# A change to a kernel

A Trainium2 kernel in raw Bass. Each change is traced through the code before it is run; then its result is given, and at the end why.

## The inputs

From the reference program:

~~~python
D_MODEL = 1024
BATCH = 1
SEQ = 512
DEPTH = 1
CHUNK = 64
N_META = 16
PAD = CHUNK - N_META
A_KDIM = 128
A_HEADS = D_MODEL // A_KDIM
A_FDIM = A_HEADS * A_KDIM
A_WIDTH = D_MODEL // 2
A_VDIM = A_WIDTH // A_HEADS
POOL_WINDOWS = (2, 4, 8, 16)
B_GROUPS = 4
B_WIDTH = D_MODEL // 2
B_GDIM = B_WIDTH // B_GROUPS
N_BRANCH = 2
SPLITS = (A_FDIM, 2 * A_FDIM, 2 * A_FDIM + A_WIDTH, 2 * A_FDIM + 2 * A_WIDTH,
          2 * A_FDIM + 2 * A_WIDTH + B_WIDTH, 2 * A_FDIM + 2 * A_WIDTH + B_WIDTH + D_MODEL)
IN_COLS = 2 * A_FDIM + 2 * A_WIDTH + B_WIDTH + N_BRANCH * D_MODEL
D_FF = ((8 * D_MODEL // 3 + 127) // 128) * 128
CONV_W = 3
EPS = 1e-6
BLOCK_Q = 128
RMS_EPS = 1e-6
MLA_HEADS = 16
MLA_Q_RANK = 256
MLA_KV_RANK = 128
MLA_NOPE_DIM = 64
MLA_ROPE_DIM = 32
MLA_V_DIM = 64
MLA_WIDTH = MLA_HEADS * MLA_V_DIM
MLA_SCALE = 1.0 / math.sqrt(MLA_NOPE_DIM + MLA_ROPE_DIM)
ROPE_THETA = 10000.0
FOX_HEADS = 16
FOX_HEAD_DIM = 64
FOX_WIDTH = FOX_HEADS * FOX_HEAD_DIM
def setup_inputs(seed=0):
    out = dict(first_inputs(seed))
    for name, value in second_inputs(seed + 1).items():
        if name != "x":
            out[name + "_2"] = value
    return out
def setup_inputs(seed=0):
    import zlib
    import numpy as np
    out = dict(_drawn_inputs(seed))
    spreads = {}
    factors = {'b_f': 8.0, 'conv_b': 7.901}
    for name, (base, spread) in spreads.items():
        noise = np.random.default_rng([zlib.crc32(name.encode()), seed]).standard_normal(out[name].shape)
        drawn = base * np.exp(spread * noise) if base else spread * noise
        out[name] = __import__('jax').numpy.asarray(drawn.astype(out[name].dtype))
    for name, factor in factors.items():
        out[name] = (out[name] * factor).astype(out[name].dtype)
    return out
~~~

## The kernel

This version passes the check below. Parts that the changes do not touch are left out, as marked.

~~~python
from contextlib import ExitStack
import numpy as np
import concourse.bass as bass
from concourse import mybir
F32 = mybir.dt.float32
F32R = mybir.dt.float32r
BF16 = mybir.dt.bfloat16
U8 = mybir.dt.uint8
ALU = mybir.AluOpType
ACT = mybir.ActivationFunctionType
AX = mybir.AxisListType
P = 128
D = 1024
KT = D // P
NM = 16
SEQ = 512
T = NM + SEQ
HALF = T // 2
EPS = 1e-6
A_HEADS = 8
A_VDIM = 64
D_FF = 2816
FT = D_FF // P
POOL_WINDOWS = (2, 4, 8, 16)
PADC = 16
CH = 128
NCH = SEQ // CH
LEVELS = 7
MASKC = 64 * (LEVELS + 1)
HEADS = 16
ROPE = 32
NOPE = 64
QW = NOPE + ROPE
DV = 64
QB = SEQ // P
MLA_SCALE = 1.0 / float(np.sqrt(QW))
FOX_SCALE = 1.0 / 8.0
NEG = -1.0e30
A_Q, A_F, A_V, A_OG, B_IN, G_A, G_B = 0, 1024, 2048, 2560, 3072, 3584, 4608
M_CQ, M_CKV, M_KPE, M_Z, X_Q, X_K, X_V, X_F, X_Z, H_A, H_B = (
    0, 256, 384, 416, 1440, 2464, 3488, 4512, 4528, 5552, 6576)
ROWS = {}
# ... lines 43 to 75 left out
    def __init__(self, unit, col, kt, x, k0, mode, slot, first, last, name):
        self.unit, self.col, self.kt, self.x, self.k0 = unit, col, kt, x, k0
        self.mode, self.slot, self.first, self.last, self.name = mode, slot, first, last, name
class Plan:
    def __init__(self):
        self.units = []
        self.pieces = []
        self.tile = {}
        self.unit_end = []
        self.uses = [0, 0]
        self.slot, self.before = [], []
        self.last, self.next_slot = {}, 0
    def unit(self, parts, kt, cols, own_place=False):
        self.units.append((parts, kt, cols))
        self.unit_end.append(0)
        self.before.append(self.last.get(self.next_slot))
        self.slot.append(self.next_slot)
        if own_place:
            self.before[-1] = None
        else:
            self.last[self.next_slot] = len(self.units) - 1
            self.next_slot = 1 - self.next_slot
        return len(self.units) - 1
    def piece(self, name, unit, col, kt, x, mode="full", slot=0, k0=0, first=True, last=True):
        if first:
            self.tile[name] = [slot, 0, self.uses[slot]]
            self.uses[slot] += 1
        self.pieces.append(Piece(unit, col, kt, x, k0, mode, slot, first, last, name))
        self.tile[name][1] = len(self.pieces)
        self.unit_end[unit] = len(self.pieces)
# ... lines 106 to 108 left out
    def two(names, w, col0, x, kt=KT, mode="full"):
        nonlocal n
        u = pl.unit([(w, 0, col0, 256, 0)], kt, 256)
        for i, name in enumerate(names):
            pl.piece(name, u, 128 * i, kt, x, mode, slot=n % 2)
            n += 1
    def pair(kind, col0, j):
        two([(kind, 2 * j), (kind, 2 * j + 1)], "w_in", col0 + 256 * j, "z")
    def gate(b, j):
        two([("g", b, 2 * j), ("g", b, 2 * j + 1)], "w_in", (G_B, G_A)[b] + 256 * j, "z")
    def branch(b, j):
        two([("y", b, 2 * j), ("y", b, 2 * j + 1)], ("w_branch_b", "w_branch_a")[b], 256 * j, ("ob", "oa")[b], kt=4)
# ... lines 121 to 213 left out
def build_program(nc: bass.Bass, a, out):
    pl = make_plan()
    NU = len(pl.units)
    ctx = ExitStack()
    with ctx:
        def at(name, shape, dt, offset):
            size = int(np.prod(shape[1:])) * {F32: 4, F32R: 4, BF16: 2, U8: 1}[dt]
            return nc.alloc_sbuf_tensor_at(name, shape, dt, offset=offset), offset + size
        def sem(name):
            return ctx.enter_context(nc.semaphore(name))
# ... lines 224 to 244 left out
        A = (o + 31) // 32 * 32
        B = A + KT * T * 4
        C = B + 2 * KT * T * 4
# ... lines 248 to 251 left out
        zlo, _ = at("zlo", [P, KT, T], F32R, e)
        xt, e = at("xt", [P, QB, D], F32, C)
        xm, e = at("xm", [NM, D], F32, e)
        prow, e = at("prow", [P, 2, P], F32, e)
        sq = [None, None]
        sq[0], e = at("sq0", [P, T], F32, e)
        sq[1], e = at("sq1", [P, T], F32, e)
        zt = [None, None]
        zt[0], e = at("zt0", [P, T], F32, e)
        zt[1], e = at("zt1", [P, T], F32, e)
        rb, e = at("rb", [P, T], F32, e)
        cstage, e = at("cstage", [P, P + HEADS + MASKC], F32, e)
        NORM_END = e
# ... lines 265 to 270 left out
        AVOFF = e
        e += 4 * T * 4
        E = [at(f"E{i}", [P, 2, T], F32, e + i * 2 * T * 4)[0] for i in range(2)]
# ... lines 274 to 284 left out
        GOFF = e
# ... lines 286 to 326 left out
        r2t, _ = at("r2t", [P, SEQ], F32, C + (2 * FT + 1) * SEQ * 4)
        htok, e = at("htok", [P, QB, D], F32, C)
        vtok, e = at("vtok", [P, 5, D], F32, e)
        YOFF = e
        Pm = [at(f"Pm{i}", [P, 1344], F32, e + i * 1344 * 4)[0] for i in range(2)]
        e += 2 * 1344 * 4
        PT = [at(f"PT{i}", [P, 14 * P], F32, e + i * 14 * P * 4)[0] for i in range(2)]
# ... lines 334 to 343 left out
        cqT, e = at("cqT", [P, 3, T], F32, e)
        nch, e = at("nch", [P, T], F32R, e)
        fgt, _ = at("fgt", [64, 2, T], F32, YOFF)
        assert e <= N0, (e, N0)
        yhi, e = at("yhi", [P, KT, SEQ], F32R, YOFF)
        ylo, e = at("ylo", [P, KT, SEQ], F32R, e)
        MIXOFF = e
        mix2, e = at("mix2", [P, KT, SEQ], F32, e)
        fq, e = at("fq", [P, 2, SEQ], F32, e)
        fk, e = at("fk", [P, 2, T], F32, e)
        assert e <= C + 95616, e - C
        mtok, _ = at("mtok", [P, QB, D], F32, C + 16384)
        fjunk, _ = at("fjunk", [P, 4, QB, 256], F32, YOFF)
        gpost, _ = at("gpost", [P, D], F32, C + 32768)
        PS = ctx.enter_context(nc.psum_tensor("PS", [P, 8, 512], F32))
        el = small[:, 0:8].rearrange("p (h c) -> p h c", h=2)
        lb, omlb, lbe, epst, fbias = small[:, 8:16], small[:, 16:24], small[:, 24:40], small[:, 40:41], small[:, 41:42]
        negmax, rowsum, rinv, ssum, lbt = small[:, 48:56], small[:, 56:64], small[:, 64:68], small[:, 72:76], small[:, 80:96]
        fsum, g12 = small[:, 96:112], small[:, 112:120]
        def col(name, k):
            r = ROWS[name][0]
            return prm[:, r + k:r + k + 1]
        w_landed = [sem(f"w_landed{i}") for i in range(2)]
        w_split = sem("w_split")
        pe_mark = sem("pe_mark")
        acc_free = [sem(f"acc_free{i}") for i in range(2)]
        act_step, dve_step = sem("act_step"), sem("dve_step")
        x_in, prm_in, const_in, late_in = sem("x_in"), sem("prm_in"), sem("const_in"), sem("late_in")
        const_ready, prm_turned, prm_ready = sem("const_ready"), sem("prm_turned"), sem("prm_ready")
        x_turned, h_copied = sem("x_turned"), sem("h_copied")
        lb_sub, lb_exp, lb_ready = sem("lb_sub"), sem("lb_exp"), sem("lb_ready")
        v_turned, v_copied = sem("v_turned"), sem("v_copied")
        f_ready, ln_ready, a_ready = sem("f_ready"), sem("ln_ready"), sem("a_ready")
        sub_ready, exp_ready, mul_ready = sem("sub_ready"), sem("exp_ready"), sem("mul_ready")
        qd_exp, qd_ready = sem("qd_exp"), sem("qd_ready")
        kd_turned, kdt_ready, upd_done, s_ready = sem("kd_turned"), sem("kdt_ready"), sem("upd_done"), sem("s_ready")
        sc_done, sc_copied, c0_copied = sem("sc_done"), sem("sc_copied"), sem("c0_copied")
        o_done, o_copied = sem("o_done"), sem("o_copied")
        pd_ready, obhi_ready = sem("pd_ready"), sem("obhi_ready")
        osq, ossd, orn, on_ready, oahi_ready, oa_ready = (sem("osq"), sem("ossd"), sem("orn"), sem("on_ready"),
                                                          sem("oahi_ready"), sem("oa_ready"))
        spilled, h_back = sem("spilled"), sem("h_back")
        mix_ready, mix2_ready = sem("mix_ready"), sem("mix2_ready")
        mixhi_ready, mixz_ready = sem("mixhi_ready"), sem("mixz_ready")
        c_ready, silu_ready, ghi_ready, g_ready = sem("c_ready"), sem("silu_ready"), sem("ghi_ready"), sem("g_ready")
        h1_ready, meta_turned, h1_meta = sem("h1_ready"), sem("meta_turned"), sem("h1_meta")
        ht_turned, ht_copied = sem("ht_turned"), sem("ht_copied")
        fl_ready, fl_abs, cum_ready, kr_ready = sem("fl_ready"), sem("fl_abs"), sem("cum_ready"), sem("kr_ready")
        xv_turned, xv_copied = sem("xv_turned"), sem("xv_copied")
        ysilu, ygt, yhi_r, y_ready = sem("ysilu"), sem("ygt"), sem("yhi_r"), sem("y_ready")
        fmixhi, fmix = sem("fmixhi"), sem("fmix")
        fin_sq, fin_sum, fin_rstd, fin_out, out_done = sem("fin_sq"), sem("fin_sum"), sem("fin_rstd"), sem("fin_out"), sem("out_done")
        class Norm:
            def __init__(self, name, src, K, n, width, sqb, ztb, rbb, gain, dst, lhs=None):
                self.src, self.K, self.n, self.width = src, K, n, width
                self.sqb, self.ztb, self.rbb, self.gain, self.dst = sqb, ztb, rbb, gain, dst
                self.lhs = lhs
                self.sq_ready, self.sq_used, self.added = sem(name + "_sq"), sem(name + "_sqd"), sem(name + "_add")
                self.summed = K == KT
                self.rb_ready, self.zt_ready = sem(name + "_rb"), sem(name + "_zt")
                self.zhi_ready, self.z_ready = sem(name + "_zhi"), sem(name + "_z")
# ... lines 405 to 418 left out
            def __init__(self, name):
                self.s_done, self.m_ready = sem(name + "s_done"), sem(name + "m_ready")
                self.p_exp, self.p_ready = sem(name + "p_exp"), sem(name + "p_ready")
                self.g_turned, self.pt_a, self.pt_v = sem(name + "g_turned"), sem(name + "pt_a"), sem(name + "pt_v")
                self.o_done, self.o_ready = sem(name + "o_done"), sem(name + "o_ready")
        mla, fox = Attn("mla_"), Attn("fox_")
        hspill = nc.dram_tensor("hspill", [P, KT * T], F32, kind="Internal").ap()
        def acc_full(name, rows=slice(0, P)):
            s = 2 * pl.tile[name][0]
            return PS[rows, s:s + 2, 0:HALF]
        def acc_real(name, rows=slice(0, P), n=SEQ):
            return PS[rows, 2 * pl.tile[name][0], 0:n]
        def halves(t):
            return t.rearrange("p (a b) -> p a b", a=2)
        def tile_done(eng, name):
            eng.wait_ge(pe_mark, pl.tile[name][1])
        def tile_free(ins, name):
            ins.then_inc(acc_free[pl.tile[name][0]], 1)
        def tile_freed(eng, name):
            slot, _, uses = pl.tile[name]
            eng.wait_ge(acc_free[slot], uses + 1)
        def chunk(c):
            return (0, NM) if c == 0 else (NM + CH * (c - 1), CH)
        order = [(("v", j), []) for j in range(4)] + [(n, []) for n in (("q", 0), ("q", 1), ("f", 0), ("f", 1))]
        qf_tiles = [[("q", 2 * p), ("q", 2 * p + 1), ("f", 2 * p), ("f", 2 * p + 1)] for p in range(4)]
# ... lines 444 to 446 left out
        for p, tiles in enumerate(beside):
            for i, n in enumerate(tiles):
                steps = [(p, i)]
                if i == 0 and p:
                    steps = [(p - 1, 9), (p, 0)]
                elif i == 7:
                    steps = [(p, 7), (p, 8)]
                order.append((n, steps))
                if n[0] == "og":
                    order.append((("pool", n[1]), []))
        order.append((("y", 0, 0), [(3, 9)]))
        ROW_LOADS = (("norm1_g", 0, "norm1"), ("lb_logits", 0, "lb0"), ("b_f", 0, "bf"), ("head_norm_g", 0, "head"),
                     ("pool_scale", 0, "pscale"), ("norm2_g", 0, "norm2"), ("final_norm_g", 0, "final"),
                     ("pre_norm_g_2", 0, "pre"), ("mla_q_norm_g_2", 0, "qn"), ("mla_kv_norm_g_2", 0, "kvn"),
                     ("conv_w", 1, "convw"), ("conv_b", 1, "convb"))
        PRM_DMAS = 16 * len(ROW_LOADS)
        def level_views(t, j):
            half, blk = 1 << j, 2 << j
            if blk <= NM:
                v = t.rearrange("p h (n b) -> p (h n) b", b=blk)
                return v[:, :, 0:half], v[:, :, half:blk], v[:, :, half - 1:half], [P, 2 * T // blk, half]
            v = t[:, :, NM:T].rearrange("p h (n b) -> p h n b", b=blk)
            return v[:, :, :, 0:half], v[:, :, :, half:blk], v[:, :, :, half - 1:half], [P, 2, SEQ // blk, half]
        ATT_OFF = [0, 144, 416, 816]
        ATT_N = [144, 272, 400, 528]
        GROUPS = [[(0, i) for i in range(4)], [(1, i) for i in range(4)], [(2, 1), (2, 2), (2, 3)],
                  [(3, 2), (3, 3), (4, 3)]]
        G_COL = [0, 512, 1024, 1408]
        def s_view(i):
            if i == 3:
                return PS[:, 5:7, 0:264]
            return PS[:, 4 if i % 2 == 0 else 5, 0:ATT_N[i]]
        block = ctx.enter_context(nc.Block())
        @block.sync
        def _(sp):
            for i in range(QB):
                sp.dma_start(xt[:, i, :], a["x"][0, P * i:P * (i + 1), :]).then_inc(x_in, 16)
            sp.dma_start(xm[:, :], a["meta_tokens"]).then_inc(x_in, 16)
            landed = [0, 0]
            def dram(name):
                t = a[name]
                return t if len(t.shape) == 2 else t.rearrange("l k n -> (l k) n")
            def load(u):
                parts, kt, cols = pl.units[u]
                s = u % 2
                if u >= 2:
                    sp.wait_ge(w_split, 2 * (u - 1))
                for part in parts:
                    if part[0] == "w_uq":
                        src = a["w_uq_2"][0].rearrange("(k p) (h c) -> p k h c", p=P, c=QW)
                        dst = raw[s][:, :].rearrange("p (k h c) -> p k h c", k=2, h=8)
                        hs = slice(part[1], part[1] + 8)
                        for k in range(2):
                            for d0, s0, n in ((0, 0, QW), (96, NOPE + 16, 16), (112, NOPE, 16)):
                                sp.dma_start(dst[:, k, :, d0:d0 + n], src[:, k, hs, s0:s0 + n])\
                                  .then_inc(w_landed[s], 16)
                                landed[s] += 16
                        continue
                    name, row0, col0, n, d0 = part
                    if name == "w_pool":
                        src = a["w_pool"][0].rearrange("g c d -> c g d")
                        dst = raw[s][:, 0:512].rearrange("p (g d) -> p g d", g=4)
                    else:
                        src = dram(name)[row0:row0 + kt * P, col0:col0 + n].rearrange("(k p) c -> p k c", p=P)
                        dst = raw[s][:, 0:kt * cols].rearrange("p (k c) -> p k c", k=kt)[:, :, d0:d0 + n]
                    sp.dma_start(dst, src).then_inc(w_landed[s], 16)
                    landed[s] += 16
            spill_at = 3
# ... lines 515 to 518 left out
            for u in range(NU):
                load(u)
                if u == spill_at:
                    sp.wait_ge(norm1.z_ready, KT)
                    sp.dma_start(hspill, hT[:, :, :].rearrange("p k t -> p (k t)")).then_inc(spilled, 16)
                if u == back_at:
                    sp.wait_ge(oa_ready, 4)
                    sp.wait_ge(spilled, 16)
                    sp.dma_start(hT2[:, :, :].rearrange("p k t -> p (k t)"), hspill).then_inc(h_back, 16)
                if u == gpost_at:
                    sp.wait_ge(fox.o_done, HEADS)
                    sp.dma_start(gpost[:, :], a["post_norm_g_2"].broadcast_to([P, D])).then_inc(late_in, 16)
                if u == meta_at:
                    sp.wait_ge(norm2.z_ready, KT)
                    sp.wait_ge(g_ready, FT)
                    sp.dma_start(xm2[:, :], a["meta_tokens_2"]).then_inc(late_in, 16)
                if u == trig_at:
                    sp.wait_ge(pe_mark, pl.tile[("dn", 7)][1])
                    sp.dma_start(trig[:, :, :], a["c_trig"]).then_inc(late_in, 16)
            for i in range(QB):
                sp.wait_ge(fin_out, i + 1)
                sp.dma_start(out[0, P * i:P * (i + 1), :], mtok[:, i, :]).then_inc(out_done, 16)
            sp.wait_ge(out_done, 16 * QB)
        @block.gpsimd
        def _(pool):
            nc.gpsimd.memset(ident[:, :], 0.0).then_inc(const_ready, 1)
            nc.gpsimd.memset(ones[:, :], 1.0).then_inc(const_ready, 1)
            nc.gpsimd.memset(pair1[:, :], 0.0).then_inc(const_ready, 1)
            pool.wait_ge(const_ready, 3)
            nc.gpsimd.affine_select(out=ident[:, :], in_=ident[:, :], compare_op=ALU.not_equal, fill=1.0,
                                    base=0, pattern=[[-1, P]], channel_multiplier=1).then_inc(const_ready, 1)
            pool.wait_ge(const_ready, 4)
            nc.gpsimd.memset(pair1[0:64, 0:64], 1.0).then_inc(const_ready, 1)
            pool.wait_ge(const_ready, 5)
            nc.gpsimd.memset(pair1[64:P, 64:P], 1.0).then_inc(const_ready, 1)
            pool.wait_ge(const_ready, 6)
            landed = [0, 0]
            for u in range(NU):
                parts, kt, cols = pl.units[u]
                s, n = u % 2, kt * cols
                landed[s] += 16 * sum(6 if p[0] == "w_uq" else 1 for p in parts)
                pool.wait_ge(w_landed[s], landed[s])
                if pl.before[u] is not None:
                    pool.wait_ge(pe_mark, pl.unit_end[pl.before[u]])
                hi_, lo_ = hi[pl.slot[u]], lo[pl.slot[u]]
                if u == pl.pool_unit:
                    pool.wait_ge(spilled, 16)
                    hi_, lo_ = wphi, wplo
                nc.gpsimd.tensor_scalar(hi_[:, 0:n], raw[s][:, 0:n], 1.0, 1.0, ALU.mult, ALU.mult)\
                  .then_inc(w_split, 1)
                pool.wait_ge(w_split, 2 * u + 1)
                nc.gpsimd.tensor_tensor(lo_[:, 0:n], raw[s][:, 0:n], hi_[:, 0:n].bitcast(F32), ALU.subtract)\
                  .then_inc(w_split, 1)
        @block.tensor
        def _(pe):
            mm, tr = nc.tensor.matmul, nc.tensor.transpose
            X = {"z": (zhi, zlo), "ob": (obhi, oblo), "oa": (oahi, oalo), "g": (ghi, glo), "cq": (cqhi, cqlo),
                 "y": (yhi, ylo), "mx": (zhi, zlo)}
            at_piece = [0]
            def gemm_pair(names, x_wait):
                parts = [gemm_steps(name) for name in names]
                for k in range(KT):
                    pe.wait_ge(x_wait, k + 1)
                    ends = [step(k) for step in parts]
                for ins in ends:
                    ins.then_inc(pe_mark, 1)
            def gemm(name, x_wait=None):
                step = gemm_steps(name)
                p = pl.pieces[at_piece[0] - 1]
                for k in range(p.kt):
                    if x_wait is not None:
                        pe.wait_ge(x_wait, p.k0 + k + 1)
                    ins = step(k)
                ins.then_inc(pe_mark, 1)
            def gemm_steps(name):
                p = pl.pieces[at_piece[0]]
                assert p.name == name, (p.name, name)
                at_piece[0] += 1
                parts, kt, cols = pl.units[p.unit]
                s = pl.slot[p.unit]
                pe.wait_ge(w_split, 2 * p.unit + 2)
                slot, _, uses = pl.tile[name]
                if p.first and uses:
                    pe.wait_ge(acc_free[slot], uses)
                W = [t[:, 0:kt * cols].rearrange("p (k c) -> p k c", k=kt)
                     for t in ((wphi, wplo) if p.x == "pd" else (hi[s], lo[s]))]
                def step(k):
                    for w, x in ((0, 0), (0, 1), (1, 0)):
                        first = p.first and k == 0 and w == 0 and x == 0
                        last = p.last and k == p.kt - 1 and w == 1
                        if p.mode == "values":
                            t0, _ = chunk(p.k0)
# ... lines 611 to 617 left out
                        else:
# ... lines 619 to 628 left out
                            else:
                                t0 = NM if p.mode == "real" and p.x != "g" else 0
                                outs = [(PS[:, 2 * slot, :], lhs, xs[:, t0:t0 + SEQ])]
                        for o_, l_, r_ in outs:
                            ins = mm(o_, l_, r_, start=first, stop=last)
                    return ins
                return step
            def stats(n, lhs):
                if n.summed:
                    pe.wait_ge(n.added, n.K - 1)
                    for b in range(2):
                        ins = mm(PS[:, 6 + b, 0:HALF], lhs[:, :], n.rbb[:, HALF * b:HALF * (b + 1)],
                                 start=True, stop=True)
                    ins.then_inc(n.sq_used, 1)
                    return
                for k in range(n.K):
                    pe.wait_ge(n.sq_ready, k + 1)
                    for b in range(2):
                        ins = mm(PS[:, 6 + b, 0:HALF], lhs[:, :], n.sqb[k % 2][:, HALF * b:HALF * (b + 1)],
                                 start=k == 0, stop=k == n.K - 1)
                    ins.then_inc(n.sq_used, 1)
            pe.wait_ge(const_ready, 6)
            pe.wait_ge(x_in, 16 * (QB + 1))
            for k in range(KT):
                ins = tr(PS[:, 5, NM * k:NM * (k + 1)], xm[:, P * k:P * (k + 1)], ident[0:NM, 0:NM])
            ins.then_inc(x_turned, 1)
            for k in range(KT):
                if k >= 4:
                    pe.wait_ge(h_copied, k - 4 + 2)
                for i in range(QB):
                    ins = tr(PS[:, k % 4, P * i:P * (i + 1)], xt[:, i, P * k:P * (k + 1)], ident[:, :])
                ins.then_inc(x_turned, 1)
            pe.wait_ge(prm_in, PRM_DMAS)
            tr(PS[:, 4, 0:NROW1], prow[0:NROW1, 0, :], ident[0:NROW1, 0:NROW1])
            tr(PS[:, 4, P:P + NROW2], prow[0:NROW2, 1, :], ident[0:NROW2, 0:NROW2]).then_inc(prm_turned, 1)
            stats(norm1, ones)
            pe.wait_ge(h_copied, KT + 1)
            def turn_values(src, j, turned, copied, tile_name):
                tile_freed(pe, tile_name)
                if j:
                    pe.wait_ge(copied, 2 * j)
                tr(PS[0:NM, 5, 0:P], src[:, 0:NM], ident[:, :])
                for c in range(1, 5):
                    t0, n = chunk(c)
                    ins = tr(PS[:, 4, P * (c - 1):P * c], src[:, t0:t0 + n], ident[:, :])
                ins.then_inc(turned, 1)
            def rec_step(p, i):
                b = 9 * p
                if i == 0:
                    pe.wait_ge(mul_ready, 8 * p + 1)
                    e = E[b % 2]
                    for hh in range(2):
                        bank = 7 - hh
                        if p:
                            if hh == 0:
# ... lines 684 to 690 left out
                        ins.then_inc(kd_turned, 1)
                    return
                if 1 <= i <= 7:
                    j = i - 1
# ... lines 695 to 719 left out
                    if i <= 4:
# ... lines 721 to 730 left out
                        ins.then_inc(upd_done, 1)
                    return
                if i == 8:
                    use = 8 * p + 7
# ... lines 735 to 745 left out
                    ins.then_inc(sc_done, 1)
                    return
                pe.wait_ge(qd_ready, p + 1)
                e = E[(b + 8) % 2]
                for c in range(5):
# ... lines 751 to 766 left out
                    ins.then_inc(o_done, 1)
            pending = None
            for n, steps in order:
                if n[0] == "pool":
                    pe.wait_ge(pd_ready, n[1] + 1)
                if n == ("v", 0):
                    gemm_pair([("v", 0), ("v", 1)], norm1.z_ready)
                elif n != ("v", 1):
                    gemm(n)
                if pending is not None:
                    j = pending
                    turn_values(E[j % 2][:, 0, :], j, v_turned, v_copied, ("v", j))
                    pending = None
                if n[0] == "v":
                    pending = n[1]
                for p, i in steps:
                    rec_step(p, i)
            for t in range(4):
# ... lines 785 to 830 left out
            def turn_h(*rs):
                for r in rs:
                    if r >= 2:
                        pe.wait_ge(ht_copied, r - 1)
                    for k in range(4):
                        ins = tr(PS[:, 4 + r % 2, P * k:P * (k + 1)],
                                 hT[:, 4 * (r % 2) + k, NM + P * (r // 2):NM + P * (r // 2 + 1)], ident[:, :])
                    ins.then_inc(ht_turned, 1)
# ... lines 839 to 852 left out
            for i in range(5):
                for j in range(2):
                    gemm(("mv", i, j), normk.z_ready if i + j == 0 else None)
            def scores(A, h, i):
                if 4 * h + i >= 2:
# ... lines 858 to 879 left out
            def turn(A, h, g):
                if g == 0:
                    pe.wait_ge(A.p_ready, h + 1)
                done = A.pt_a if g % 2 == 0 else A.pt_v
                if 2 * h + g // 2:
                    pe.wait_ge(done, 2 * h + g // 2)
                for x, (j, i) in enumerate(GROUPS[g]):
                    o_ = ATT_OFF[i] + (0 if j == 0 else NM + P * (j - 1))
                    n = NM if j == 0 else P
                    ins = tr(PS[0:n, 2 + g % 2, P * x:P * (x + 1)], Pm[h % 2][:, o_:o_ + n], ident[:, :])
                ins.then_inc(A.g_turned, 1)
            def weigh(A, h):
                pe.wait_ge(A.pt_a, 2 * h + 2)
                pe.wait_ge(A.pt_v, 2 * h + 2)
                if h:
                    pe.wait_ge(A.o_ready, h)
                r = 64 * (h % 2)
                for j, (c0, q0, n) in enumerate(((0, 0, 512), (512, 0, 512), (1024, 128, 384), (1408, 256, 256),
                                                 (1664, 384, 128))):
                    rows = NM if j == 0 else P
                    ins = mm(PS[r:r + 64, 7, q0:q0 + n], vtok[0:rows, j, 64 * h:64 * h + 64],
                             PT[h % 2][0:rows, c0:c0 + n], start=j == 0, stop=j == 4, skip_group_check=True)
                ins.then_inc(A.o_done, 1)
            def attention(A, project, between):
                for h in range(HEADS + 2):
# ... lines 905 to 914 left out
                    for i in range(1, 4):
                        if 1 <= h <= HEADS:
                            turn(A, h - 1, i)
                        if h < HEADS and i < 3:
                            scores(A, h, i + 1)
            def mla_project(h):
                for x in ([0, 1] if h == 0 else [h + 1]):
                    if x < HEADS:
                        gemm(("mq", x), normq.z_ready if x == 0 else None)
                        if h == 0:
                            gemm(("mk", x))
            def mla_between(h):
                if 1 <= h < HEADS - 1:
                    gemm(("mk", h + 1))
# ... lines 929 to 936 left out
            def gates(b):
                for j in range(4):
                    for m in range(2):
                        gemm(("hg", b, 2 * j + m))
                    if j == 0:
                        pe.wait_ge(y_ready, KT * (b + 1))
                    for m in range(2):
                        gemm(("hy", b, 2 * j + m))
# ... lines 945 to 947 left out
                if k:
                    turn_values(nzt[(k - 1) % 2][:, :], k - 1, xv_turned, xv_copied, ("xv", k - 1))
            turn_values(nzt[(KT - 1) % 2][:, :], KT - 1, xv_turned, xv_copied, ("xv", KT - 1))
            pe.wait_ge(xv_copied, 2 * KT)
            pe.wait_ge(cum_ready, 1)
            def fox_project(h):
                if h == 0:
                    gemm(("xq", 0))
                    gemm(("xk", 0))
            def fox_between(h):
                if h < HEADS - 2:
                    gemm((("xq", "xk")[h % 2], h // 2 + 1))
            pe.wait_ge(acc_free[1], pl.tile[("xv", KT - 1)][2] + 1)
            attention(fox, fox_project, fox_between)
            pe.wait_ge(fox.pt_a, 2 * HEADS)
            pe.wait_ge(fox.pt_v, 2 * HEADS)
            for k in range(KT):
                gemm(("xz", k))
            gates(1)
            gemm_pair([("fin", 0, 0), ("fin", 0, 1)], fmix)
            for j in range(4):
                for i in range(QB):
                    if j or i >= 2:
                        gemm(("fin", j, i))
            assert at_piece[0] == len(pl.pieces)
        @block.scalar
        def _(act):
            A_ = nc.scalar.activation
            steps = [0]
            def tick(ins):
                steps[0] += 1
                ins.then_inc(act_step, 1)
            def settle():
                act.wait_ge(act_step, steps[0])
            for name, half, dst in ROW_LOADS:
                src = a[name]
                flat = {1: "(t p) -> t p", 2: "l (t p) -> (l t) p", 3: "l w (t p) -> (l w t) p"}[len(src.shape)]
                r0, n = ROWS[dst]
                n = 16 if name == "lb_logits" else n
                r0 -= P * half
                act.dma_start(prow[r0:r0 + n, half, :], src.rearrange(flat, p=P)).then_inc(prm_in, 16)
            act.dma_start(cstage[:, 0:P], a["c_causal"]).then_inc(const_in, 16)
            act.dma_start(cstage[:, P:P + HEADS], a["c_pick"]).then_inc(const_in, 16)
            act.dma_start(cstage[:, P + HEADS:], a["c_level"]).then_inc(const_in, 16)
            act.dma_start(inv_n[:, :], a["c_inv"]).then_inc(const_in, 16)
            with nc.allow_non_contiguous_dma(reason="sixteen biases, one for each of sixteen partitions"):
                act.dma_start(fbias[0:HEADS, :], a["fox_forget_b_2"].rearrange("l (h o) -> (l h) o", o=1))\
                   .then_inc(const_in, 16)
            def norm_sq(n, k):
                dst = n.sqb[k % 2]
                if n.summed:
                    if k == 0:
                        dst = n.rbb
                    elif k >= 3:
                        act.wait_ge(n.added, k - 2)
                elif k >= 2:
                    act.wait_ge(n.sq_used, k - 1)
                A_(dst[:, :], n.src(k), ACT.Square).then_inc(n.sq_ready, 1)
            def norm_rb(n):
                act.wait_ge(n.sq_used, 1 if n.summed else n.K)
                tick(A_(halves(n.rbb[:, :]), PS[:, 6:8, 0:HALF], ACT.Ln, scale=1.0 / n.width, bias=epst))
                settle()
                A_(n.rbb[:, :], n.rbb[:, :], ACT.Exp, scale=-0.5).then_inc(n.rb_ready, 1)
            def norm_hi(n, k):
                act.wait_ge(n.zt_ready, k + 1)
                A_(n.dst(k)[0], n.ztb[k % 2][:, :], ACT.Copy).then_inc(n.zhi_ready, 1)
# ... lines 1014 to 1016 left out
            act.wait_ge(lb_sub, 1)
            A_(lbe, lbt, ACT.Exp).then_inc(lb_exp, 1)
            norm_rb(norm1)
            for k in range(KT):
                norm_hi(norm1, k)
            def rec_step(p, i):
                b = 9 * p
                def level_exp(x):
                    act.wait_ge(sub_ready, 8 * p + x + 1)
                    t = E[(b + x) % 2]
                    v = t[:, :, 0:400] if x == 0 else t[:, :, NM:T] if x - 1 >= 4 else t[:, :, :]
                    A_(v, v, ACT.Exp).then_inc(exp_ready, 1)
                if i == 0:
                    act.wait_ge(a_ready, 2 * p + 2)
                    if p:
                        act.wait_ge(s_ready, 4 * p)
                    tick(A_(el, av[p % 2][:, :, NM - 1:400:P], ACT.Exp))
                    level_exp(0)
                elif i <= 6:
                    level_exp(i + 1)
                elif i == 7:
                    act.wait_ge(sc_done, 8 * p + 6)
                    A_(E[(b + 8) % 2][:, :, :], av[p % 2][:, :, :], ACT.Exp).then_inc(qd_exp, 1)
                elif i == 9:
                    for c in range(5):
# ... lines 1042 to 1044 left out
            def rec_after(p):
                act.wait_ge(sub_ready, 8 * p + 2)
                t = E[(9 * p + 1) % 2][:, :, :]
                A_(t, t, ACT.Exp).then_inc(exp_ready, 1)
                for hh in range(2):
                    act.wait_ge(kd_turned, 2 * p + hh + 1)
                    tick(A_(kdt[0:NM, hh, 0, :], PS[0:NM, 7 - hh, 0:P], ACT.Copy))
                    A_(kdt[:, hh, 1:4, :], PS[:, 7 - hh, P:4 * P].rearrange("p (c k) -> p c k", c=3), ACT.Copy)\
                        .then_inc(kdt_ready, 1)
            for name, hooks in order:
# ... lines 1055 to 1066 left out
                elif kind == "q":
                    if p >= 2:
                        act.wait_ge(o_done, 5 * (p - 1))
                    tile_free(A_(halves(qf[p % 2][:, hh, :]), src, ACT.Silu), name)
                elif kind == "f":
                    if p >= 2:
                        act.wait_ge(o_done, 5 * (p - 1))
                    tile_free(A_(halves(kf[p % 2][:, hh, :]), src, ACT.Sigmoid, bias=col("bf", h)), name)
                    act.wait_ge(f_ready, h + 1)
                    t = av[p % 2][:, hh, :]
                    A_(t, t, ACT.Ln).then_inc(ln_ready, 1)
                elif kind == "og":
                    tile_free(A_(halves(og[:, h, :]), src, ACT.Silu), name)
                elif kind == "pool":
                    A_(halves(obhi[:, h, :]), src, ACT.Copy, scale=col("pscale", h)).then_inc(obhi_ready, 1)
                elif kind == "g":
# ... lines 1083 to 1086 left out
                    dst = mix[:, name[2], :] if h == 0 else ga(name[2])
                    tile_free(A_(halves(dst), src, ACT.Sigmoid), name)
                else:
                    tile_free(A_(halves(pin[:, h, PADC:]), src, ACT.Copy), name)
                if hooks and hooks[-1][1] == 0:
                    rec_after(hooks[-1][0])
            act.wait_ge(o_copied, 20)
            for t in range(2):
                A_(E[0][:, t, :], oT[:, t, :], ACT.Square).then_inc(osq, 1)
            for t in range(4):
                act.wait_ge(ossd, t + 1)
                if t >= 2:
                    act.wait_ge(on_ready, t - 1)
                tick(A_(halves(E[1][:, t % 2, :]), PS[:, 6:8, 0:HALF], ACT.Ln, scale=1.0 / A_VDIM, bias=epst))
                settle()
                A_(E[1][:, t % 2, :], E[1][:, t % 2, :], ACT.Exp, scale=-0.5).then_inc(orn, 1)
                act.wait_ge(on_ready, t + 1)
                A_(oahi[:, t, :], oT[:, t, :], ACT.Copy).then_inc(oahi_ready, 1)
# ... lines 1105 to 1118 left out
            for j in range(FT // 2):
# ... lines 1120 to 1124 left out
                for k in (2 * j, 2 * j + 1):
                    act.wait_ge(c_ready, k + 1)
                    A_(cb[k % 2][:, :], cb[k % 2][:, :], ACT.Silu).then_inc(silu_ready, 1)
                for k in (2 * j, 2 * j + 1):
                    tile_freed(act, ("vv", k))
                    A_(ghi[:, k, :], gt[k % 2][:, :], ACT.Copy).then_inc(ghi_ready, 1)
            for k in range(KT):
# ... lines 1132 to 1139 left out
                if k == 4:
                    act.wait_ge(fm_done, 2)
                    tick(A_(rm[:, :], rm[:, :], ACT.Ln, scale=1.0 / D, bias=epst))
                    settle()
                    A_(rm[:, :], rm[:, :], ACT.Exp, scale=-0.5).then_inc(fm_rb, 1)
                if k == 5:
                    act.wait_ge(fm_z, 1)
                    A_(zhi[:, :, 0:NM], zm[:, :, :], ACT.Copy).then_inc(fm_hi, 1)
            act.wait_ge(fsum_done, 1)
            A_(r1l[:, :], PS[:, 6, :], ACT.Ln, scale=1.0 / D, bias=epst).then_inc(r1_log, 1)
            act.wait_ge(r1_log, 1)
            A_(r2t[:, :], r1l[:, :], ACT.Exp, scale=-1.0).then_inc(r1sq, 1)
            act.wait_ge(r2in, 1)
            A_(r2t[:, :], r2t[:, :], ACT.Ln, scale=1.0 / D, bias=epst).then_inc(r2log, 1)
            act.wait_ge(r2in, 2)
            A_(nrb[:, NM:T], r2t[:, :], ACT.Exp, scale=-0.5).then_inc(rz_ready, 1)
            A_(r1[:, :], r1l[:, :], ACT.Exp, scale=-0.5).then_inc(r1_ready, 1)
            for k in range(KT):
                act.wait_ge(h1_z, k + 1)
                A_(zhi[:, k, NM:T], nzt[k % 2][:, NM:T], ACT.Copy).then_inc(h1_hi, 1)
            def h_out(*rs):
                for r in rs:
                    act.wait_ge(ht_turned, r + 1)
                    A_(htok[:, r // 2, SEQ * (r % 2):SEQ * (r % 2 + 1)], PS[:, 4 + r % 2, :], ACT.Copy)\
                        .then_inc(ht_copied, 1)
            def compressed(k, name):
                tile_done(act, name)
                tile_free(A_(halves(cqT[:, k, :]), acc_full(name), ACT.Copy), name)
                tile_freed(act, name)
# ... lines 1169 to 1190 left out
            settle()
            A_(f1, f1, ACT.Ln, bias=ones[0:HEADS, 0:1]).then_inc(fl_abs, 1)
            h_out(6, 7)
            def k_out(x):
                tile_done(act, ("mk", x))
                if x >= 2:
                    act.wait_ge(mla.s_done, 4 * (x - 1))
                tile_free(A_(halves(kh[x % 2][0:NOPE, :]), acc_full(("mk", x), slice(0, NOPE)), ACT.Copy), ("mk", x))
# ... lines 1199 to 1225 left out
            def mla_project(h):
                if h == 0:
                    k_out(0)
                    k_out(1)
            def mla_between(h):
                if 1 <= h < HEADS - 1:
                    k_out(h + 1)
            attention(mla, mla_project, mla_between)
            def gated(kind, A, b):
                act.wait_ge(A.o_ready, HEADS)
                for k in range(KT):
                    tile_done(act, (kind, k))
                    if k >= 2:
                        act.wait_ge(ygt, KT * b + k - 1)
                    tile_free(A_(nsq[k % 2][:, 0:SEQ], acc_real((kind, k)), ACT.Silu), (kind, k))
                    act.wait_ge(ygt, KT * b + k + 1)
                    A_(yhi[:, k, :], nzt[k % 2][:, 0:SEQ], ACT.Copy).then_inc(yhi_r, 1)
            def gates(b):
                act.wait_ge(y_ready, KT * (b + 1))
                for k in range(KT):
                    if k >= 2:
                        tile_freed(act, ("hy", b, k - 2))
                    tile_done(act, ("hg", b, k))
                    tile_free(A_(nsq[k % 2][:, 0:SEQ], acc_real(("hg", b, k)), ACT.Sigmoid), ("hg", b, k))
# ... lines 1250 to 1256 left out
            def fq_out(x):
                tile_done(act, ("xq", x))
                if x >= 2:
                    act.wait_ge(fox.s_done, 4 * (2 * x - 2))
                tile_free(A_(fq[:, x % 2, :], acc_real(("xq", x)), ACT.Copy, scale=FOX_SCALE), ("xq", x))
            def fk_out(x):
                tile_done(act, ("xk", x))
                tile_free(A_(halves(fk[:, x % 2, :]), acc_full(("xk", x)), ACT.Copy), ("xk", x))
            def fox_project(h):
                if h == 0:
                    fq_out(0)
                    fk_out(0)
            def fox_between(h):
                if h < HEADS - 2:
                    (fq_out, fk_out)[h % 2](h // 2 + 1)
# ... lines 1272 to 1286 left out
            settle()
            A_(ssum, ssum, ACT.Exp, scale=-0.5).then_inc(fin_rstd, 1)
        @block.vector
        def _(dve):
            V = nc.vector
            steps = [0]
            def tick(ins):
                steps[0] += 1
                ins.then_inc(dve_step, 1)
            def settle():
                dve.wait_ge(dve_step, steps[0])
            def norm_add(n, k):
                if k:
                    dve.wait_ge(n.sq_ready, k + 1)
                    if k > 1:
                        dve.wait_ge(n.added, k - 1)
                    V.tensor_tensor(n.rbb[:, :], n.rbb[:, :], n.sqb[k % 2][:, :], ALU.add).then_inc(n.added, 1)
# ... lines 1304 to 1345 left out
            def norm_zt(n, k):
                if k == 0:
                    dve.wait_ge(n.rb_ready, 1)
                V.scalar_tensor_tensor(out=n.ztb[k % 2][:, :], in0=n.src(k), scalar=col(n.gain, k),
                                       in1=n.rbb[:, :], op0=ALU.mult, op1=ALU.mult).then_inc(n.zt_ready, 1)
            def norm_lo(n, k):
                dve.wait_ge(n.zhi_ready, k + 1)
                h_, l_ = n.dst(k)
                V.tensor_tensor(l_, n.ztb[k % 2][:, :], h_.bitcast(F32), ALU.subtract).then_inc(n.z_ready, 1)
            def norm_split(n):
                for k in range(n.K + 1):
                    if k < n.K:
                        if k >= 2:
                            dve.wait_ge(n.z_ready, k - 1)
                        norm_zt(n, k)
                    if k >= 1:
                        norm_lo(n, k - 1)
            norm_split(norm1)
            def values_out(j, turned, copied, dst):
                dve.wait_ge(turned, j + 1)
                V.tensor_copy(dst[0:NM, 0, P * j:P * (j + 1)], PS[0:NM, 5, 0:P]).then_inc(copied, 1)
                V.tensor_copy(dst[:, 1:5, P * j:P * (j + 1)], PS[:, 4, :].rearrange("p (c f) -> p c f", c=4))\
                 .then_inc(copied, 1)
# ... lines 1369 to 1399 left out
                def mul(x):
                    dve.wait_ge(exp_ready, 8 * p + x + 1)
                    t = E[(b + x) % 2]
                    if x == 0:
                        V.tensor_tensor(t[:, :, 0:400], t[:, :, 0:400], kk[:, :, 0:400], ALU.mult).then_inc(mul_ready, 1)
                        return
                    tl, tr_, _, _ = level_views(t, x - 1)
                    ql = level_views(q, x - 1)[1]
                    kl = level_views(kk, x - 1)[0]
                    tick(V.tensor_tensor(tr_, tr_, ql, ALU.mult))
                    V.tensor_tensor(tl, tl, kl, ALU.mult).then_inc(mul_ready, 1)
# ... lines 1411 to 1438 left out
                def state(c):
                    dve.wait_ge(upd_done, 4 * p + c + 1)
                    if c == 0:
                        V.tensor_copy(Sc[:, :, 0, :], PS[:, 7, 0:P].rearrange("p (h v) -> p h v", h=2)).then_inc(s_ready, 1)
                        return
                    dve.wait_ge(s_ready, 4 * p + c)
                    for hh in range(2):
                        ins = V.scalar_tensor_tensor(out=Sc[:, hh, c, :], in0=Sc[:, hh, c - 1, :], scalar=el[:, hh, c:c + 1],
                                                     in1=PS[:, 7, 64 * hh:64 * hh + 64], op0=ALU.mult, op1=ALU.add)
                        if hh == 0:
                            tick(ins)
                    ins.then_inc(s_ready, 1)
# ... lines 1451 to 1481 left out
            def pool_out(g):
                n = ("pool", g)
                dve.wait_ge(obhi_ready, g + 1)
                tile_free(V.scalar_tensor_tensor(out=halves(oblo[:, g, :]), in0=acc_full(n), scalar=col("pscale", g),
                                                 in1=halves(obhi[:, g, :].bitcast(F32)), op0=ALU.mult,
                                                 op1=ALU.subtract), n)
# ... lines 1488 to 1513 left out
            def branch_b(k):
                n = ("y", 0, k)
                tile_done(dve, n)
                tile_freed(dve, ("g", 0, k))
                tile_free(V.tensor_tensor(halves(mix[:, k, :]), acc_full(n), halves(mix[:, k, :]), ALU.mult), n)
# ... lines 1519 to 1611 left out
            def sums_add(k):
                for x, (sq_, acc) in enumerate(((qa, suma), (qb, sumb))):
                    dve.wait_ge(fsq, 2 * k + x + 1)
                    if k > 1:
                        dve.wait_ge(fadd, 2 * (k - 2) + x + 1)
                    V.tensor_tensor(acc[:, :], acc[:, :], sq_[k % 2][:, :], ALU.add).then_inc(fadd, 1)
# ... lines 1618 to 1728 left out
            def mla_project(h):
                for x in ([0, 1] if h == 0 else [h + 1]):
                    if x < HEADS:
                        n = ("mq", x)
                        tile_done(dve, n)
                        if x >= 2:
                            dve.wait_ge(mla.s_done, 4 * (x - 1))
                        tile_free(V.scalar_tensor_tensor(out=qh[x % 2][:, :], in0=acc_real(n), scalar=MLA_SCALE,
                                                         in1=trig[:, 0, NM:T], op0=ALU.mult, op1=ALU.mult), n)
            attention(mla, mla_project)
            def gated(kind, A, b):
                dve.wait_ge(A.o_ready, HEADS)
                for k in range(KT):
                    tile_freed(dve, (kind, k))
                    if k >= 2:
                        dve.wait_ge(y_ready, KT * b + k - 1)
                    V.tensor_tensor(nzt[k % 2][:, 0:SEQ], omla[:, k, :], nsq[k % 2][:, 0:SEQ], ALU.mult).then_inc(ygt, 1)
                    dve.wait_ge(yhi_r, KT * b + k + 1)
                    V.tensor_tensor(ylo[:, k, :], nzt[k % 2][:, 0:SEQ], yhi[:, k, :].bitcast(F32), ALU.subtract)\
                     .then_inc(y_ready, 1)
# ... lines 1749 to 1775 left out
            for j in range(4):
                cols = slice(256 * j, 256 * (j + 1))
                for i in range(QB):
                    n = ("fin", j, i)
                    dve.wait_ge(fin_sq, QB * j + i + 1)
                    tile_free(V.tensor_tensor(mtok[:, i, cols], acc_real(n, n=256), gpost[:, cols], ALU.mult), n)
            for i in range(2, QB):
# ... lines 1783 to 1788 left out
_OUTS = [((1, SEQ, D), "float32")]
def kernel(**inputs):
# ... lines 1791 to 1796 left out
    for name, value in every.items():
        value = np.ascontiguousarray(value)
        arrays[f"in_{name}"] = value
        args[name] = nc.dram_tensor(f"in_{name}", value.shape, mybir.dt.from_np(value.dtype), kind="ExternalInput").ap()
    out = nc.dram_tensor("out_0", _OUTS[0][0], F32, kind="ExternalOutput").ap()
# ... lines 1802 to 1805 left out
~~~

## The check

Each version is built for the chip and then run in the instruction-level simulator with its race detector on. The run must end, and the outputs must be finite and agree with the reference within bounds. A version can fail by a data race, a semaphore race, a deadlock, NaN or inf, wrong values, a read of memory that it has not written, or a refusal by the build. The simulator fills memory that was never written with NaN and refuses most reads of bytes that still belong to an earlier tile.

## Change 1, to the kernel above

~~~diff
--- before.py
+++ after.py
@@ -479,9 +479,10 @@
         block = ctx.enter_context(nc.Block())
         @block.sync
         def _(sp):
-            for i in range(QB):
-                sp.dma_start(xt[:, i, :], a["x"][0, P * i:P * (i + 1), :]).then_inc(x_in, 16)
             sp.dma_start(xm[:, :], a["meta_tokens"]).then_inc(x_in, 16)
+            for cols in (slice(0, D // 2), slice(D // 2, D)):
+                for i in range(QB):
+                    sp.dma_start(xt[:, i, cols], a["x"][0, P * i:P * (i + 1), cols]).then_inc(x_in, 16)
             landed = [0, 0]
             def dram(name):
                 t = a[name]
@@ -653,6 +654,8 @@
                 ins = tr(PS[:, 5, NM * k:NM * (k + 1)], xm[:, P * k:P * (k + 1)], ident[0:NM, 0:NM])
             ins.then_inc(x_turned, 1)
             for k in range(KT):
+                if k == KT // 2:
+                    pe.wait_ge(x_in, 16 * (2 * QB + 1))
                 if k >= 4:
                     pe.wait_ge(h_copied, k - 4 + 2)
                 for i in range(QB):
@@ -972,8 +975,13 @@
             assert at_piece[0] == len(pl.pieces)
         @block.scalar
         def _(act):
-            A_ = nc.scalar.activation
-            steps = [0]
+            steps, table = [0], [None]
+            def A_(out_, in_, func, **kw):
+                need = {ACT.Ln: "log_exp", ACT.Exp: "log_exp"}.get(func, func if func in (ACT.Silu, ACT.Sigmoid) else None)
+                if need == "log_exp" and table[0] != need:
+                    nc.scalar.preload_act_table_set("natural_log_exp_and_others")
+                table[0] = need or table[0]
+                return nc.scalar.activation(out_, in_, func, **kw)
             def tick(ins):
                 steps[0] += 1
                 ins.then_inc(act_step, 1)
~~~

### Trace

1. The diff, hunk by hunk.
 - Sync queue: the `xm` load moves to the front. The four whole-row `xt[:, i, :]` loads become eight half-row loads, columns 0:512 for i = 0..3, then columns 512:1024 for i = 0..3. All nine increment `x_in` by 16. Buffers: `xm` and `xt` in SBUF.
 - Tensor queue: inside the `xt` transpose loop, at k == 4, a new `pe.wait_ge(x_in, 16 * (2 * QB + 1))`. PSUM banks 0..3, semaphore `x_in`.
 - Scalar queue: `A_` becomes a function that remembers the last table kind in `table[0]`. It issues `preload_act_table_set("natural_log_exp_and_others")` before a Ln or Exp when the last kind was something else. No buffer and no semaphore is named.

2. Coverage of the new loads. D = 1024, so the two `cols` slices are 0:512 and 512:1024. For i = 0 the source is `a["x"][0, 0:128, 0:512]` and the destination is `xt[:, 0, 0:512]`, both [128, 512]. For i = 3 in the second pass, the source is rows 384:512 and columns 512:1024, and the destination is `xt[:, 3, 512:1024]`. The union is all of `xt`, with no byte written twice. Each row run is 2048 contiguous bytes, each load's descriptors are far below the per-engine descriptor limit, and both sides have partition or row count 128 outermost. The loads are sound in shape, dtype and bounds.

3. Which columns each transpose reads. The transpose reads `xt[:, i, P * k:P * (k + 1)]`. For k = 0 that is columns 0:128; for k = 3, columns 384:512; for k = 4, columns 512:640; for k = 7, columns 896:1024. So k = 0..3 need the first four half loads, and k = 4..7 need the last four. The split of the loop at `KT // 2` = 4 matches the split of the columns.

4. Values of `x_in`. In the old code five DMAs gave 5 * 16 = 80 in total, and `pe.wait_ge(x_in, 16 * (QB + 1))` asked for 80, the complete total. In the new code nine DMAs give 144. The unchanged wait still asks for 80, and the new one asks for 16 * 9 = 144. The second wait equals the full total, so after it every one of the nine loads has landed. That closes k = 4..7.

5. Does the wait for 80 mean that `xm` and columns 0:512 have landed? The sync engine issues all nine DMAs with no wait among them: the loop body is only `sp.dma_start(...)` followed by `.then_inc(x_in, 16)`. `load(0)` and `load(1)` also start without a `w_split` wait, since that comes only for `u >= 2`. So nothing holds the second-half loads back until the first five are complete, and all nine may be in flight at once.

6. The increments taken apart. The Trainium skill's page on DMA bandwidth and descriptors says that a DMA posts +1 from each of its engines as that engine's share lands, that completion is not FIFO per issuing engine, and that two DMAs in flight sharing one semaphore can let a threshold meant for the earlier one pass on the later one's increments. With 128 partitions each load uses 16 engines. One possible state has `xm` done at 16, three first-half loads done at 48, the load i = 3 of columns 0:512 at 10 of 16, and the load i = 0 of columns 512:1024 at 6 of 16. The sum is 16 + 48 + 10 + 6 = 80. The wait passes while six engines' shares of `xt[:, 3, 0:512]` are missing. Taken by whole DMAs, any five of the nine also reach 80.

7. Does another line order those loads before the read? Before the transposes the tensor engine waits for `const_ready` 6, which comes from GpSimd memsets and selects and concerns no load. `x_turned` and `h_copied` are downstream of the transposes. The wait on `h_copied` begins only at k = 4, and the new 144 wait stands just before it. Thus the k = 0 transpose of `xt[:, 3, 0:128]`, and even the transposes of `xm`, rest on the 80 alone. The suspicion stands: the wait can be met by different sets of increments, and the read behind it is then unordered with the write.

8. Do other waits in the printed code take an intermediate total of loads in flight? `prm_in` waits for `PRM_DMAS`, 16 per row load, all of them. `w_landed[s]` waits for a running total, but `load(u)` for u >= 2 waits for `w_split` at 2 * (u - 1), that is, unit u - 2 split, so a slot holds only one unit's loads in flight. `out_done` waits for 64, its full total. The 80 out of 144 is thus a new kind of wait in this kernel.

9. The new wait and deadlock. 144 is reached by DMAs that depend on nothing from the tensor engine, so the k = 4 wait always ends. The banks 0..3 for k >= 4 still wait for `h_copied` at k - 2: 2 for k = 4 and 5 for k = 7, unchanged.

10. The scalar wrapper. `A_` returns the activation, so `.then_inc` and `tick(...)` still attach to it. A call such as `A_(rb, ..., ACT.Ln, scale=..., bias=epst)` passes its keywords on. Square and Copy give need None and leave `table[0]` as it was. The first Exp on `lbe` loads the set; the Ln and Exp in `norm_rb` load nothing further. After Sigmoid in kind "f", the Ln on `av` loads again. The Trainium skill's ScalarE page lists this set as holding both exp and ln. The preload sits on the same queue, touches no SBUF tile and no semaphore, and so adds no ordering. How the builder treats the call is not printed, and nothing shown refuses it.

11. Weighing. The shapes, the column split, the 144 wait and the table wrapper close. The remaining fault is the unchanged threshold 80 on a semaphore that now has nine unordered increments of 16 pending. It is present on every schedule as an ambiguous wait, while the stale read of `xt` or `xm` is its possible consequence. The forecast is a semaphore race reported at `pe.wait_ge(x_in, 16 * (QB + 1))`, with a data race on `xt` as the next most likely name for it.

Verdict before the run: it fails with a semaphore race (chance of passing: 5 in 100).

### Result

The version failed with a semaphore race.

~~~text
SemaphoreRace: PE (I-1033) waits for semaphore $108 x_in >= 80, which can be met by SP (I-167) (incremented it to 16), SP (I-168) (incremented it to 32), SP (I-169) (incremented it to 48), SP (I-170) (incremented it to 64), SP (I-171) (incremented it to 80) and also by SP (I-171) (incremented it to 80), SP (I-172) (incremented it to 96), SP (I-173) (incremented it to 112), SP (I-174) (incremented it to 128), SP (I-175) (incremented it to 144): on hardware the wait may pass after either.
~~~

## Trying a fix

Steps 5 to 7 found this fault. PE (I-1033) waits for x_in >= 80, while SP (I-167) to SP (I-175) raise $108 to 144 with nothing between them. The second-half loads need another semaphore; out_done is idle then and costs no new one.

~~~diff
--- before.py
+++ after.py
@@ -483,5 +483,6 @@
             for cols in (slice(0, D // 2), slice(D // 2, D)):
                 for i in range(QB):
-                    sp.dma_start(xt[:, i, cols], a["x"][0, P * i:P * (i + 1), cols]).then_inc(x_in, 16)
+                    sp.dma_start(xt[:, i, cols], a["x"][0, P * i:P * (i + 1), cols])\
+                      .then_inc(out_done if cols.start else x_in, 16)
             landed = [0, 0]
             def dram(name):
@@ -540,5 +541,5 @@
                 sp.wait_ge(fin_out, i + 1)
                 sp.dma_start(out[0, P * i:P * (i + 1), :], mtok[:, i, :]).then_inc(out_done, 16)
-            sp.wait_ge(out_done, 16 * QB)
+            sp.wait_ge(out_done, 16 * 2 * QB)
         @block.gpsimd
         def _(pool):
@@ -656,5 +657,5 @@
             for k in range(KT):
                 if k == KT // 2:
-                    pe.wait_ge(x_in, 16 * (2 * QB + 1))
+                    pe.wait_ge(out_done, 16 * QB)
                 if k >= 4:
                     pe.wait_ge(h_copied, k - 4 + 2)
~~~

x_in now totals 80, all from xm and the first halves. out_done reaches 64 from the second halves before k = 4. Its four output stores follow fin_out, which depends on the transposes behind that wait, so they cannot meet it early; the last wait takes the full 128. The risks are an unprinted wait on either semaphore and a fault in the scalar preload that the race hid. Both look small. Chance of passing: 87 in 100.

The patched version passed the check.

The code shows that `x_in` totals 80 again, and the pass bears out that the tensor engine's wait for 64 on `out_done` has one meeting set. The lines that raise `fin_out` are left out. The patch cures the fault and keeps the early start on the first halves; the patched version was not run on a chip. It gives up a separate meaning for `out_done`, which now counts loads and stores. The scalar preload passed with the rest, but no run tested it alone.

## Why change 1 failed

The rule comes from the Trainium skill's DMA page: DMAs in flight complete in no fixed order, and two that share a semaphore can fill each other's count. A threshold below the pending total therefore names no particular loads. Before the change only five loads used `x_in`, so 80 was its full total. By that page a chip could read stale `xm` or `xt` bytes (not run).

The trace in hindsight. The forecast was right, by the true cause. Steps 5 to 7 decided it.

Step 10 misquotes one call: "`A_(rb, ..., ACT.Ln, scale=..., bias=epst)`". The code has `A_(halves(n.rbb[:, :]), PS[:, 6:8, 0:HALF], ACT.Ln, ...)`. The keywords do pass through as stated. Step 6 gives every load 128 partitions, but `xm` has only 16; a slowest dim of 16 still gives 16 engines, so its sums stand.

Step 8's "a new kind of wait in this kernel" rested on left-out lines, since the waits on `late_in` and `const_in` are not printed. The pass settles step 10's doubt for the build and the simulator: `preload_act_table_set` stays in the patched version.

The patched version makes `out_done` pass through an intermediate total too, 64 of 128. That wait is sound, because the output stores follow `fin_out` and so are ordered after it. An increment that a wait did not count is safe when it is ordered after the wait, or after the increments that the wait counted.

To carry over. When loads are split or added on one semaphore, recheck every wait below the new total: an intermediate threshold names no particular DMAs while later ones may already be in flight.
